# A change to a kernel

A Trainium2 kernel in raw Bass. Each change is traced through the code before it is run; then its result is given, and at the end why.

## The inputs

From the reference program:

~~~python
D_MODEL = 1024
BATCH = 1
SEQ = 512
DEPTH = 1
GRID_W = 64
CTX_LEN = 256
H_RET = 4
RET_DK = 128
RET_DV = 128
RET_W = H_RET * RET_DV
H_GDN = 4
GDN_DK = 128
GDN_DV = 128
GDN_W = H_GDN * GDN_DV
SHORT_CONV = 3
CHUNK = 128
ROPE_BASE = 10000.0
N_STATE = 2 * RET_W + 2 * GDN_W + 4 * H_GDN
N_QUERY = 2 * RET_W + 2 * GDN_W + 2 * D_MODEL
N_IN = N_STATE + N_QUERY
N_EXPERTS = 64
TOP_K = 8
N_GROUPS = 8
TOPK_GROUPS = 4
D_EXPERT = 256
D_SHARED = 256
ROUTED_SCALE = 2.5
EXPERT_BLOCK = 128
EPS = 1e-6
D_MIX = D_MODEL
CONV_CH = D_MIX // 2
CONV_WIDTH = 31
N_HEADS = 8
HEAD_DIM = (D_MIX - CONV_CH) // N_HEADS
ATTN_W = N_HEADS * HEAD_DIM
NA_ROWS = 8
NA_COLS = 16
QB_W = 16
KB_W = 32
N_EXPERTS_2 = 16
D_EXPERT_2 = 2048
EC_FACTOR = 2
N_MOD = 6
NEG_INF = -1e30
W_IN_COLS = 2 * CONV_CH + 3 * ATTN_W
_drawn_inputs = setup_inputs
def setup_inputs(seed=0):
    out = dict(first_inputs(seed))
    for name, value in second_inputs(seed + 1).items():
        if name != "x":
            out[name + "_2"] = value
    return out
def setup_inputs(seed=0):
    import zlib
    import numpy as np
    out = dict(_drawn_inputs(seed))
    spreads = {}
    factors = {'norm_mix_post': 3.65,
     'norm_ffn_post': 5.486,
     'ret_gn_w': 4.362,
     'gdn_norm_w': 4.1,
     'ctx_2': 3.268,
     'b_mod_2': 4.5,
     'norm_mix_g_2': 8.0,
     'conv_b_2': 8.0,
     'conv_ln_g_2': 8.0,
     'conv_ln_b_2': 8.0,
     'rpb_2': 8.0,
     'norm_ffn_g_2': 8.0}
    for name, (base, spread) in spreads.items():
        noise = np.random.default_rng([zlib.crc32(name.encode()), seed]).standard_normal(out[name].shape)
        drawn = base * np.exp(spread * noise) if base else spread * noise
        out[name] = jnp.asarray(drawn.astype(out[name].dtype))
    for name, factor in factors.items():
        out[name] = (out[name] * factor).astype(out[name].dtype)
    return out
~~~

## The kernel

This version passes the check below. Parts that the changes do not touch are left out, as marked.

~~~python
from contextlib import ExitStack
import concourse.bass as bass
import numpy as np
from concourse import mybir
ALU = mybir.AluOpType
ACT = mybir.ActivationFunctionType
F32 = mybir.dt.float32
I32 = mybir.dt.int32
U32 = mybir.dt.uint32
AX = mybir.AxisListType.X
EPS = 1e-6
NX, NC = 4, 2
# ... lines 13 to 51 left out
    cols, at = {}, 0
# ... lines 53 to 78 left out
    def up(self, *step):
        self.n += self.unit
        assert self.total is None or self.n <= self.table[step], (step, self.n)
        if self.total is None:
            self.table[step] = self.n
        return self.sem, self.unit
    def at(self, *step):
        return self.sem, self.table[step] if self.total is not None else 0
    def now(self):
        return self.sem, self.n
# ... lines 89 to 107 left out
        self.arena, self.at, self.hi = arena, lo, hi
# ... lines 109 to 121 left out
class Kernel:
    W = 53100
    def __init__(self, nc, ctx, I, out):
        self.nc, self.I, self.out = nc, I, out
        self.S = Signals(nc, ctx)
        self.arena = ctx.enter_context(nc.sbuf_tensor("arena", [128, self.W], F32))
        self.ps = [ctx.enter_context(nc.psum_tensor(f"b{i}", [128, 512], F32)) for i in range(8)]
        cst = Area(self.arena, 0, self.W)
        self.CT = cst(NCONST)
        self.C = {k: self.CT[:, a:a + n] for k, (a, n) in CCOLS.items()}
        self.ident = self.C["ident"]
        self.C["iota64"] = self.C["iota"][:, 0:64]
        self.X0 = cst.at
        self.X = cst(4096).rearrange("p (t d) -> p t d", t=4)
        self.R0 = cst.at
        self.G1, self.A2, self.S2, self.G2 = cst(1024), cst(1024), cst(1024), cst(1024)
# ... lines 138 to 141 left out
        self.HT = ar(8 * 768).rearrange("p (k n) -> p k n", k=8)
# ... lines 143 to 155 left out
    def tiny(self, n):
        self.small_at += n
        assert self.small_at <= 1024
        return self.small[:, self.small_at - n:self.small_at]
class Norm:
    def __init__(self, K, name, tiles, bufs, trash, ssc, dstT, banks, shared=True):
        self.shared = shared
        self.K, self.name, self.tiles, self.bufs, self.trash = K, name, tiles, bufs, trash
        self.ssc, self.dstT, self.banks = ssc, dstT, banks
        S = K.S
        self.mm, self.dve, self.act, self.pool = S("norm_mm"), S("norm_dve"), S("norm_act"), S("norm_pool")
    def bank(self, i, half):
        return self.K.ps[self.banks[(2 * i + half) % len(self.banks)]]
    def square(self, e, i):
        n, r = self.name, self.ssc[:, i:i + 1]
        e.wait_ge(*self.act.now())
        e.activation(self.trash, self.tiles[i][0], ACT.Square, accum_out=r).then_inc(*self.act.up(n, "sq", i))
        e.wait_ge(*self.act.at(n, "sq", i))
        e.activation(r, r, ACT.Sqrt, bias=self.K.eps, scale=1.0 / 1024).then_inc(*self.act.up(n, "rms", i))
    def scale(self, e, i):
        n, nb, r = self.name, len(self.bufs), self.ssc[:, i:i + 1]
        src, A, _, _ = self.tiles[i]
        e.wait_ge(*self.act.at(n, "rms", i))
        e.reciprocal(r, r).then_inc(*self.dve.up(n, "rms", i))
        e.wait_ge(*self.dve.at(n, "rms", i))
        if i >= nb:
            e.wait_ge(*self.mm.at(n, i - nb, 1))
        e.scalar_tensor_tensor(out=self.bufs[i % nb], in0=src, scalar=r, in1=A, op0=ALU.mult, op1=ALU.mult).then_inc(*self.dve.up(n, "scaled", i))
    def shift(self, e, i):
        n, b = self.name, self.bufs[i % len(self.bufs)]
        e.wait_ge(*self.dve.at(n, "scaled", i))
        e.tensor_tensor(b, b, self.tiles[i][2], ALU.add).then_inc(*(self.pool if self.shared else self.dve).up(n, "row", i))
    def row(self, e, i):
        e.wait_ge(*(self.pool if self.shared else self.dve).at(self.name, "row", i))
    def transpose(self, e, i):
        n, nb, N = self.name, len(self.bufs), len(self.banks)
        self.row(e, i)
        for half in range(2):
            before = 2 * i + half - N
            if before >= 0:
                e.wait_ge(*(self.dve if self.shared and before % 2 else self.act).at(n, *self.last(before % 2), before // 2))
# ... lines 197 to 207 left out
    def out_dve(self, e, i):
        n, col = self.name, self.tiles[i][3]
        e.wait_ge(*self.mm.at(n, i, 1))
        e.tensor_copy(self.dstT[:, 4:8, col:col + 128], heads(self.bank(i, 1)[:, :])).then_inc(*self.dve.up(n, "out", i))
# ... lines 212 to 226 left out
    def shifts(self, e):
        for i in range(len(self.tiles)):
            self.shift(e, i)
# ... lines 230 to 238 left out
class Rows:
    def __init__(self, K, name, rows, gains, banks):
        self.K, self.name, self.rows, self.gains, self.banks = K, name, rows, gains, banks
        S = K.S
        self.mm, self.dve, self.act = S("rows_mm"), S("rows_dve"), S("rows_act")
# ... lines 244 to 262 left out
    def take_dve(self, e, n):
        dst, _, _, gain, plus = self.rows[n]
        if gain is not None:
            for h in range(2):
                cs = slice(h * 512, (h + 1) * 512)
# ... lines 268 to 276 left out
def first_rows(K):
    S, C, I, ps, msb, HT = K.S, K.C, K.I, K.ps, K.msb, K.HT
    rows_at = K.area(K.R0, K.R0 + 4096)
    hb, trash = [rows_at(1024) for _ in range(3)], rows_at(1024)
# ... lines 281 to 287 left out
    mm, dve, act_ = S("first_mm"), S("first_dve"), S("first_act")
    tiles = [K.X[:, i, :] for i in range(4)] + [cx[:, i, :] for i in range(2)]
    K.first = dve
# ... lines 291 to 294 left out
    def sp(e):
        e.dma_start(K.scT[0], I["cT"]).then_inc(*came_c.up())
        e.dma_start(K.X[:, 0:2, :], x_rows[:, 0:2, :]).then_inc(*came_t[0].up("x", 0))
# ... lines 298 to 301 left out
    def act(e):
        e.dma_start(K.X[:, 2:4, :], x_rows[:, 2:4, :]).then_inc(*came_t[1].up("x", 1))
        e.dma_start(cx, I["ctx"].rearrange("(t p) d -> p t d", p=128)).then_inc(*came_t[2].up("x", 2))
        e.dma_start(modcol, I["modcol"]).then_inc(*came_b.up("first"))
# ... lines 306 to 310 left out
        for i in range(6):
# ... lines 312 to 314 left out
            e.activation(trash, tiles[i], ACT.Square, accum_out=r).then_inc(*act_.up("sq", i))
            e.wait_ge(*act_.at("sq", i))
            e.activation(r, r, ACT.Sqrt, bias=K.eps, scale=1.0 / 1024).then_inc(*act_.up("rms", i))
# ... lines 318 to 326 left out
    def out_act(e, i):
        e.wait_ge(*mm.at("T", i, 0))
        e.activation(HT[:, 0:4, i * 128:i * 128 + 128], heads(bank(i, 0)[:, :]), ACT.Copy).then_inc(*act_.up("out", i))
    def out_dve(e, i):
        e.wait_ge(*mm.at("T", i, 1))
        e.tensor_copy(HT[:, 4:8, i * 128:i * 128 + 128], heads(bank(i, 1)[:, :])).then_inc(*dve.up("out", i))
    def dve_(e):
# ... lines 334 to 349 left out
        e.wait_ge(*came_b.at("first"))
# ... lines 351 to 393 left out
def projections(K):
    S, C, I, ps, HT = K.S, K.C, K.I, K.ps, K.HT
    ar = K.area(K.keep1)
    K.FM = FM = ar(12 * 772).rearrange("p (b n) -> p b n", b=12)
    K.RK = RK = ar(3072).rearrange("p (t n) -> p t n", t=6)
    K.RV = RV = ar(3072).rearrange("p (t n) -> p t n", t=6)
    K.RQ = RQ = ar(2048).rearrange("p (t n) -> p t n", t=4)
    GABf = ar(96)
    K.GAB = GABf.rearrange("p (t n) -> p t n", t=6)
    K.keep2 = ar.at
# ... lines 404 to 410 left out
    K.lg, K.alog, K.dtb = lgs[:, 0:8], lgs[:, 8:16], lgs[:, 16:24]
    came_w = [S.dma("win0"), S.dma("win1")]
    came_ab, came_cw, came_lg = S.dma("wab"), S.dma("convw"), S.dma("decays")
    mm, dve, act_, pool_ = S("proj_mm"), S("proj_dve"), S("proj_act"), S("proj_pool")
    K.proj_act, K.proj_dve, K.proj_pool, K.came_lg = act_, dve, pool_, came_lg
    SC = 128.0 ** -0.5
    groups = []
    for ci, (kind, b0) in enumerate((("g", 0), ("v", 4), ("q", 8)), 1):
# ... lines 419 to 439 left out
    def pe(e):
        for i, (kind, ci, dst, where, _) in enumerate(groups):
            if i == 1:
                e.wait_ge(*K.first.at("tokens", 1, 7))
# ... lines 444 to 455 left out
            for k in range(8):
# ... lines 457 to 460 left out
                elif kind in "gvq":
                    f, lo, n = where
                    if i == 0:
                        e.wait_ge(*K.first.at("tokens", 0, k))
# ... lines 465 to 471 left out
    def take_act(e, i):
        e.wait_ge(*mm.at(i))
        e.activation(groups[i][2], ps[i % 8][:, 0:width(i)], ACT.Copy,
                     scale=SC if groups[i][0] == "rk" else 1.0).then_inc(*act_.up("out", i))
# ... lines 476 to 478 left out
    def act(e):
        e.wait_ge(*K.first.at("tokens", 1, 7))
# ... lines 481 to 488 left out
    def dve_(e):
        e.wait_ge(*K.first.at("tokens", 1, 7))
# ... lines 491 to 512 left out
    def pool(e):
        e.wait_ge(*K.first.at("tokens", 1, 7))
# ... lines 515 to 518 left out
    K.wrq, K.came_wrq = wr[0], came_w[0]
    K.rope_k = Rope(K, "k", RK)
    K.rope_q = Rope(K, "q", RQ)
    return pe, dve_, act, pool, sp
class Rope:
    def __init__(self, K, name, M):
        C, S = K.C, K.S
# ... lines 526 to 531 left out
    def dve(self, e):
# ... lines 533 to 537 left out
        e.tensor_tensor(self.t1, u[2], u[1], ALU.subtract).then_inc(*v.up(n, "first"))
# ... lines 539 to 544 left out
class ModRows:
    def __init__(self, K, mring, mres):
        S, I = K.S, K.I
        self.K, self.mring = K, mring
# ... lines 549 to 554 left out
        self.mm, self.dve = S("modrow_mm"), S("modrow_dve")
# ... lines 556 to 597 left out
def by_heads(K):
    S, FM, ps = K.S, K.FM, K.ps
    ar = K.area(K.keep2)
    ar(128), ar(36)
    K.KT = KT = ar(3072).rearrange("p (h n) -> p h n", h=4)
    K.QT = QT = ar(2048).rearrange("p (h n) -> p h n", h=4)
    K.KM = KM = ar(3072).rearrange("p (t n) -> p t n", t=6)
    K.VM = VM = ar(3072).rearrange("p (t n) -> p t n", t=6)
    K.keep3 = ar.at
# ... lines 607 to 609 left out
    SC = 128.0 ** -0.5
    mm, dve, act_, pool_ = S("heads_mm"), S("heads_dve"), S("heads_act"), S("heads_pool")
    K.heads_mm, K.heads_dve, K.heads_act, K.heads_pool = mm, dve, act_, pool_
# ... lines 613 to 653 left out
    def act(e):
        e.wait_ge(*K.proj_dve.end())
        for i in range(len(groups)):
            if i == N_TM:
                for name, r in (("k", rk), ("q", rq)):
                    e.wait_ge(*dve.at("sum", name))
                    e.activation(r, r, ACT.Sqrt, bias=K.eps, scale=1.0).then_inc(*act_.up("sqrt", name))
# ... lines 661 to 664 left out
    def l2(e, name, M, tiles, r):
        n = tiles * 4
        m3 = M.rearrange("p t (h d) -> p (t h) d", h=4)
        e.wait_ge(*pool_.at("sq", name))
        e.tensor_reduce(r, sqs[:, 0:n * 128].rearrange("p (a d) -> p a d", d=128), AX, ALU.add).then_inc(*dve.up("sum", name))
# ... lines 670 to 689 left out
    def pool(e):
        e.wait_ge(*mm.at(N_TM - 1))
        e.wait_ge(*K.proj_act.end())
        for name, M, tiles, last in (("k", KM, 6, 11), ("q", GQ, 4, 15)):
# ... lines 694 to 697 left out
            if name == "q":
                e.wait_ge(*dve.at("sum", "k"))
            e.tensor_tensor(sqs[:, 0:n * 128].rearrange("p (a d) -> p a d", d=128), m3, m3, ALU.mult).then_inc(*pool_.up("sq", name))
# ... lines 701 to 709 left out
def retention(K):
    S, C, ps = K.S, K.C, K.ps
# ... lines 712 to 722 left out
    K.keep4 = ar.at
    ra = K.area(K.R0, K.R0 + 4096)
    K.RO = RO = ra(2048).rearrange("p (t n) -> p t n", t=4)
    K.GO = ra(2048).rearrange("p (t n) -> p t n", t=4)
# ... lines 727 to 729 left out
    K.LA = LA = K.tiny(48).rearrange("p (t n) -> p t n", t=6)
    K.BE = BE = K.tiny(48).rearrange("p (t n) -> p t n", t=6)
# ... lines 732 to 734 left out
    mm, dve, act_, pool_ = S("ret_mm"), S("ret_dve"), S("ret_act"), S("ret_pool")
    K.ret = (mm, dve, act_, pool_)
    orders = ((4, 5, 0, 1, 2, 3), (5, 4, 3, 2, 1, 0))
# ... lines 738 to 740 left out
    bank = {g: ps[i % 7] for i, g in enumerate(groups)}
# ... lines 742 to 785 left out
    def act(e):
        all_of(e, K.heads_mm, K.heads_dve, K.rope_q.v)
        e.wait_ge(*K.came_lg.at())
        for h in range(4):
            e.activation(DT[:, h, :], C["dist"], ACT.Exp, scale=lg[:, h:h + 1]).then_inc(*act_.up("dt", h))
            e.activation(tmpd[:, h, :], C["dist"], ACT.Exp, scale=lg[:, 4 + h:5 + h]).then_inc(*act_.up("tmpd", h))
        for h in range(8):
            e.activation(QD[:, h, :], C["row1" if h < 4 else "row128"], ACT.Exp, scale=lg[:, h:h + 1]).then_inc(*act_.up("qd", h))
        e.wait_ge(*dve.at("kd"))
        e.activation(KD, KD, ACT.Exp).then_inc(*act_.up("kd"))
        e.activation(CD, lg, ACT.Exp, scale=128.0).then_inc(*act_.up("cd"))
# ... lines 797 to 805 left out
        e.activation(w1, w1, ACT.Exp, scale=-1.0).then_inc(*act_.up("exp"))
# ... lines 807 to 815 left out
        e.tensor_tensor(DT, DT, per_col(C["up"], 4), ALU.mult).then_inc(*dve.up("dt", 0))
# ... lines 817 to 885 left out
def delta_rule(K):
    S, C, ps = K.S, K.C, K.ps
# ... lines 888 to 899 left out
    K.gate0 = K.arena[:, K.keep1 + 13824:K.keep1 + 17408], K.arena[:, K.keep4 + 2048:K.keep4 + 2560]
    K.came_gate0 = S.dma("wout0")
    assert K.keep1 + 17408 <= K.keep2
    rows = ModRows(K, mring, mres)
    mm, dve, act_, pool_ = S("gdn_mm"), S("gdn_dve"), S("gdn_act"), S("gdn_pool")
    K.gdn = (mm, dve, act_, pool_)
    K.modrows = rows
# ... lines 907 to 917 left out
    first = {}
# ... lines 919 to 946 left out
    bank = {x: ps[i % 7] for i, x in enumerate(order)}
    before = {x: order[i - 7] for i, x in enumerate(order) if i >= 7}
# ... lines 949 to 985 left out
    def pe_small(e, n, u):
        s, d, t = units[n]
        B = sets[n % 3]
        X, XT, P, BT = B["XX"][:, 0:256], B["XX"][:, 256:512], B["A"][:, 0:256], B["BT"]
# ... lines 990 to 1017 left out
    def pe_large(e, n, u):
        s, d, t = units[n]
        B = sets[n % 3]
# ... lines 1021 to 1076 left out
    def act_small(e, n, kind, lv):
        s, d, t = units[n]
        B = sets[n % 3]
# ... lines 1080 to 1084 left out
        elif lv == 6:
            r = half(d)
            e.wait_ge(*mm.at(n, ("XX", 6)))
            e.activation(heads(XTF[d])[r, :, half(1 - d)], h64(p[r, 0:256]), ACT.Copy, scale=-1.0).then_inc(*act_.up(n, ("XX", 6)))
    def act_large(e, n, ph):
        s, d, t = units[n]
        B = sets[n % 3]
        if ph == 0:
# ... lines 1093 to 1098 left out
            e.activation(B["A"], B["A"], ACT.Exp, scale=-1.0).then_inc(*act_.up(n, "A"))
# ... lines 1100 to 1125 left out
    def dve_small(e, n, ph):
        s, d, t = units[n]
        B = sets[n % 3]
        XX = B["XX"]
# ... lines 1130 to 1154 left out
    def dve_large(e, n, ph):
        s, d, t = units[n]
        B = sets[n % 3]
# ... lines 1158 to 1192 left out
        elif ph == 17:
            if t < 4 and first[t] != n:
                e.wait_ge(*mm.at(n, "O"))
                e.wait_ge(*act_.at(first[t], "O"))
# ... lines 1197 to 1201 left out
                    e.tensor_copy(S_[d], p[:, :]).then_inc(*dve.up(n, "S"))
# ... lines 1203 to 1206 left out
                    e.tensor_tensor(S_[d], S_[d], p[:, :], ALU.add).then_inc(*dve.up(n, "S"))
# ... lines 1208 to 1214 left out
    def pool_small(e, n, ph):
        s, d, t = units[n]
        B = sets[n % 3]
# ... lines 1218 to 1233 left out
    def pool_large(e, n, ph):
        s, d, t = units[n]
        B = sets[n % 3]
# ... lines 1237 to 1253 left out
def mixer_out(K):
    S, C, I, ps, HT, X = K.S, K.C, K.I, K.ps, K.HT, K.X
# ... lines 1256 to 1268 left out
    K.KFc = KFc = RYf[:, 0:1024].rearrange("p (b n) -> p b n", b=4)
    K.VTc = VTc = RYf[:, 1024:2048].rearrange("p (t n) -> p t n", t=2)
    K.A1x, K.S1x = GYf[:, 0:1024], GYf[:, 1024:2048]
    cbufs = [GT[:, i, 1024:2048] for i in range(2)]
    K.ss2 = ss2 = K.tiny(20)
    K.H2T = K.area(K.base1)(4096).rearrange("p (k n) -> p k n", k=8)
    r1, r2, r3 = K.tiny(16), K.tiny(16), K.tiny(16)
    K.ssm = ssm = K.tiny(12)
# ... lines 1277 to 1284 left out
    mm, dve, act_, pool_ = S("out_mm"), S("out_dve"), S("out_act"), S("out_pool")
    K.mix = (mm, dve, act_, pool_)
    K.came_rows = came_rows
# ... lines 1288 to 1298 left out
    K.norm2, K.rows_first2 = norm, rows2
    came_cx, came_gain2, K.came_h2 = S.dma("cx2"), S.dma("gains2"), S.dma("h2rows")
# ... lines 1301 to 1305 left out
    bank = {g: ps[(i + 7) % 8] for i, g in enumerate(groups)}
# ... lines 1307 to 1315 left out
    def sp(e):
        all_of(e, *K.gdn)
        all_of(e, K.modrows.mm, K.modrows.dve)
        for n in range(1, 10):
# ... lines 1320 to 1331 left out
            if n == 4:
                e.wait_ge(*dve.at("sums"))
                e.dma_start(X, I["x"].rearrange("(t p) d -> p t d", p=128)).then_inc(*came_x.up("again"))
# ... lines 1335 to 1338 left out
        e.dma_start(gw2, I["gains_2"][:, 0, :]).then_inc(*came_gain2.up("first"))
# ... lines 1340 to 1422 left out
    def wo(e, t, cs=(0, 1)):
# ... lines 1424 to 1448 left out
    def act(e):
        all_of(e, *K.gdn)
        for n in range(6):
# ... lines 1452 to 1457 left out
            if n == 1:
                e.wait_ge(*dve.at("sums"))
                e.activation(r2, r2, ACT.Sqrt, bias=K.eps, scale=1.0 / 128).then_inc(*act_.up("sqrt", 2))
                e.activation(r3, r3, ACT.Sqrt, bias=K.eps, scale=1.0 / 128).then_inc(*act_.up("sqrt", 3))
# ... lines 1462 to 1473 left out
        for t in range(4):
# ... lines 1475 to 1480 left out
            e.activation(RGf[:, 0:1024], O, ACT.Square, accum_out=ssm[:, t:t + 1]).then_inc(*act_.up("sq", t))
            e.wait_ge(*act_.now())
            e.activation(ssm[:, t:t + 1], ssm[:, t:t + 1], ACT.Sqrt, bias=K.eps, scale=1.0 / 1024).then_inc(*act_.up("rms", t))
# ... lines 1484 to 1511 left out
    def dve_(e):
# ... lines 1513 to 1519 left out
        e.tensor_tensor(q1, RO3, RO3, ALU.mult).then_inc(*dve.up("sq"))
        e.wait_ge(*dve.now())
        e.tensor_reduce(r2, q1, AX, ALU.add).then_inc(*dve.up("sum"))
        e.wait_ge(*pool_.at("sq"))
        e.tensor_reduce(r3, q2, AX, ALU.add).then_inc(*dve.up("sums"))
        e.wait_ge(*act_.at("sqrt", 3))
        e.reciprocal(r2, r2).then_inc(*dve.up("inv", 2))
        e.reciprocal(r3, r3).then_inc(*dve.up("inv", 3))
        e.wait_ge(*dve.at("inv", 2))
        e.tensor_tensor(RO3, RO3, per_row(r2, 16, 128), ALU.mult).then_inc(*dve.up("ry", 0))
# ... lines 1530 to 1540 left out
        for t in range(4):
            for c in range(2):
                for kind, at in (("ro", 0), ("go", 1024)):
                    cs = slice(at + c * 512, at + (c + 1) * 512)
                    e.wait_ge(*mm.at(kind, t, c))
                    e.tensor_tensor(GT[:, t, cs], GT[:, t, cs], bank[kind, t, c][:, :], ALU.mult).then_inc(*dve.up(kind, t, c))
                cs = slice(c * 512, (c + 1) * 512)
# ... lines 1548 to 1558 left out
        for t in range(4):
# ... lines 1560 to 1565 left out
            e.tensor_tensor(X[:, t, :], X[:, t, :], O, ALU.add).then_inc(*dve.up("x", t))
            if t == 0:
                e.wait_ge(*came_gain2.at("first"))
# ... lines 1569 to 1583 left out
    def pool(e):
        all_of(e, *K.gdn)
        e.tensor_tensor(q2, GO3, GO3, ALU.mult).then_inc(*pool_.up("sq"))
# ... lines 1587 to 1604 left out
def experts(K):
    S, C, I, ps = K.S, K.C, K.I, K.ps
# ... lines 1607 to 1615 left out
    K.after_ring = ar.at
# ... lines 1617 to 1622 left out
    Y = [rows(512) for _ in range(4)]
# ... lines 1624 to 1631 left out
    NR, CAPB, D, G1, G2, H, Z = (ar(64) for _ in range(7))
# ... lines 1633 to 1648 left out
    mm, dve, act_, pool_ = S("moe_mm"), S("moe_dve"), S("moe_act"), S("moe_pool")
# ... lines 1650 to 1681 left out
    def sp(e):
# ... lines 1683 to 1690 left out
        for i, y in enumerate(rest):
# ... lines 1692 to 1701 left out
        for n, w in enumerate(order):
# ... lines 1703 to 1708 left out
    def pe(e):
# ... lines 1710 to 1752 left out
        for u in range(2):
            for j in range(2):
                x = e.matmul(ps[7][64 * j:64 * j + 64, u * 160:u * 160 + 160], K.ident[:, 64 * u:64 * u + 64], TB, start=True, stop=True, skip_group_check=True)
        x.then_inc(*mm.up("table2"))
        tokens_T(e, 0)
        for i in range(N + 1):
# ... lines 1759 to 1785 left out
            if i < N:
# ... lines 1787 to 1789 left out
                e.transpose(ps[2 + i % 2][:, 0:128], HD[i % 2], K.ident).then_inc(*mm.up("hidT", i))
# ... lines 1791 to 1796 left out
    def shared_hid(e, n):
# ... lines 1798 to 1800 left out
        for j in range(2):
            x = e.transpose(ps[2][:, hs(j)], HS[n % 2][:, hs(j)], K.ident)
# ... lines 1803 to 1816 left out
    def tokens_T(e, i):
# ... lines 1818 to 1824 left out
        for c in range(4):
            x = e.transpose(p[:, hs(c)], XG[i % 6][:, hs(c)], K.ident)
        x.then_inc(*mm.up("xt", i))
    def act(e):
# ... lines 1829 to 1846 left out
        for i in range(N + 1):
# ... lines 1848 to 1854 left out
            if i > 0:
# ... lines 1856 to 1860 left out
                e.activation(Y[q % 4], ps[4 + q % 2][:, :], ACT.Copy, scale=WS[:, b:b + 1]).then_inc(*act_.up("y", q))
# ... lines 1862 to 1870 left out
        up = XGT[n % 2].rearrange("p c n -> p (c n)")[:, 0:256].rearrange("p (j f) -> p j f", j=2)
# ... lines 1872 to 1939 left out
    def place(e):
# ... lines 1941 to 1946 left out
        e.tensor_scalar(G2[0:64, :], NR[0:64, :], nrc, None, ALU.is_gt).then_inc(*dve.up("G2"))
# ... lines 1948 to 1950 left out
        e.tensor_reduce(rcol, G2[0:64, :], AX, ALU.add).then_inc(*dve.up("rcol"))
# ... lines 1952 to 2012 left out
        e.scalar_tensor_tensor(out=GI.bitcast(I32), in0=ps[7][:, 0:160], scalar=C["below"], in1=E0, op0=ALU.add, op1=ALU.add).then_inc(*dve.up("slots"))
# ... lines 2014 to 2042 left out
    def pool(e):
# ... lines 2044 to 2056 left out
        for i in range(N):
# ... lines 2058 to 2064 left out
            e.indirect_dma_start(K.yd[i % 3], off(GI.bitcast(U32)[:, b:b + 1]), Y[i % 4], None, bounds_check=1023,
# ... lines 2066 to 2070 left out
    pdump, pdump2 = K.tiny(1), K.tiny(1)
    gcol, wcol = K.tiny(1), K.tiny(1)
# ... lines 2073 to 2076 left out
    def more(e):
# ... lines 2078 to 2080 left out
    def ov_sp(e, k):
# ... lines 2082 to 2085 left out
        counts["sp"] = n = more(e)
# ... lines 2087 to 2100 left out
    def ov_first(e):
# ... lines 2102 to 2104 left out
        ov_slots(e, slice(1, 2), slice(65, 66))
# ... lines 2106 to 2108 left out
        e.indirect_dma_start(xr, None, K.h2d2, off(gcol.bitcast(U32)), bounds_check=1023, oob_is_err=False).then_inc(o["xg"], 16)
    def ov_pool(e, last):
        if isinstance(e, Count):
            return
        counts["pool"] = n = more(e)
        with e.Fori(0, n) as i:
            e.wait_ge(o["yc"], i + 1)
            e.tensor_tensor(pdump, C["below"], C["below"], ALU.add)
# ... lines 2117 to 2121 left out
            e.tensor_tensor(pdump2, C["below"], C["below"], ALU.add).then_inc(o["free"], 16)
            ov_slots(e, bass.ds(i + 2, 1), bass.ds(i + 66, 1))
            e.wait_ge(o["idx"], i * 32 + 64)
            e.tensor_tensor(pdump, C["below"], C["below"], ALU.add)
            e.drain()
            ov_rows(e)
    def ov_pe(e):
        if isinstance(e, Count):
            return
        with e.Fori(0, more(e)) as i:
            e.wait_ge(o["xg"], i * 16 + 16)
            for c in range(4):
                x = e.transpose(b_t[:, hs(c)], xr[:, hs(c)], K.ident)
# ... lines 2135 to 2143 left out
            e.transpose(b_ht[:, 0:128], hd, K.ident).then_inc(o["ht"], 1)
# ... lines 2145 to 2150 left out
    def ov_dve(e):
        if isinstance(e, Count):
            return
        with e.Fori(0, more(e)) as i:
# ... lines 2155 to 2161 left out
            e.tensor_scalar(yb, b_dn[:, :], wcol, None, ALU.mult).then_inc(o["yc"], 1)
    def ov_act(e):
        if isinstance(e, Count):
            return
        with e.Fori(0, more(e)) as i:
            e.wait_ge(o["gu"], i + 1)
            e.activation(hd, b_gu[:, 0:128], ACT.Silu).then_inc(o["si"], 1)
    K.moe = (mm, dve, act_, pool_, *yout)
    return pe, dve_, act, pool, sp
def combine(K):
    S, ps, X = K.S, K.ps, K.X
    at = K.area(K.keep1 + 8192)
    late = K.area(K.keep1 + 28672)
    YA, YB = ([at(1024) for _ in range(4)] for _ in range(2))
    YC = [at(1024), at(1024), at(1024), late(1024)]
    trash, trash2 = late(1024), late(1024)
    tile = [K.yd[i].rearrange("(t p h) d -> t p (h d)", t=4, h=2) for i in range(3)]
# ... lines 2179 to 2185 stand in the diff
        for t in range(4):
            for i, Y in enumerate((YA, YB, YC)):
                e.dma_start(Y[t], tile[i][t]).then_inc(*came_y[3 * t + i].up("y", t))
    def begin(e):
# ... lines 2190 to 2203 stand in the diff
            if t > 1:
                norm_x.out_act(e, t - 2)
        square(e, 3)
        norm_x.out_act(e, 2)
        norm_x.out_act(e, 3)
# ... lines 2209 to 2223 stand in the diff
        e.reciprocal(r, r).then_inc(*dve.up("rms", t))
        e.wait_ge(*dve.now())
# ... lines 2226 to 2244 stand in the diff
    ar = K.area(K.keep1 + 2048)
    fm = lambda n: ar(4 * n).rearrange("p (b n) -> p b n", b=4)
    K.QF, K.KF = QF, KF = fm(512), fm(512)
    K.VT = VT = ar(2048).rearrange("p (t n) -> p t n", t=4)
    K.VC, K.CY, K.YCT, K.YAT = VC, CY, YCT, YAT = fm(542), fm(512), fm(512), fm(512)
    ar(128)
    table_at = {6: ar.at, 7: ar.at + 768, 4: K.keep1 + 12536, 5: K.keep1 + 13304}
    ar(1664)
    cw = fm(32)
    mask = ar(768)
    ar(256)
    gain = ar(1024)
    K.keep5 = ar.at
    table_at.update({h: K.keep5 + 8192 + 768 * h for h in range(4)})
    none_at = K.keep5 + 11776
    none = K.arena[:, none_at:none_at + 256]
    whole = lambda h: K.arena[:, table_at[h]:table_at[h] + 768]
# ... lines 2262 to 2265 left out
    K.bias = bias
    K.lnc = lnc = K.tiny(8)
    K.VP = [VT[:, g, :] for g in range(4)] + [gain[:, 0:512], gain[:, 512:1024], K.arena[:, K.keep5 + 11264:K.keep5 + 11776]]
    came_r, came_m = [S.dma(f"rpb{i}") for i in range(4)], S.dma("gnw")
    pairs = K.tiny(7).bitcast(I32)
    came_pairs, kept_v, K.came_vp = S.dma("convw"), S.dma("wrt"), S.dma("xg0")
    wr = [ar(4096), ar(4096), K.area(K.keep1 + 12504)(4096)]
    came_cw, K.came_ln, came_gain = S.dma("convw2"), S.dma("lnr"), S.dma("gains2")
    came_w = [S.dma("win2_0"), S.dma("win2_1"), S.dma("win2_2")]
    mm, dve, act_, pool_ = S("proj2_mm"), S("proj2_dve"), S("proj2_act"), S("proj2_pool")
    K.proj2 = (mm, dve, act_, pool_)
    norm = K.norm3
    K.rows_b2 = rows = Rows(K, "block2b", [(K.G1, 2, "selx", None, 0.0), (K.S2, 3, "selx", None, 0.0), (K.G2, 5, "selx", None, 0.0),
# ... lines 2279 to 2284 left out
    number = {g: i for i, g in enumerate(order)}
    by = lambda i: dve if groups[i][0] == "vc" else act_
    def sp(e):
        for ci in range(5):
            if ci == 2:
                norm.done(e)
                e.wait_ge(*K.comb.at("x", 3))
# ... lines 2292 to 2302 left out
        for t in range(4):
            e.wait_ge(*act_.at("out", number["v", t]))
            e.dma_start(K.vd[t * 128:(t + 1) * 128, :], VT[:, t, :]).then_inc(*kept_v.up("values", t))
        for h in (4, 5):
            e.dma_start(whole(h), I["rpb_2"][h]).then_inc(*came_r[h % 4].up(h))
    def pe(e):
        for i in range(len(groups) - 1):
            kind, ci, where = groups[i]
            if kind == "v" and where < 2:
                norm.transpose(e, where)
            if i == 2:
                norm.transpose(e, 2)
                norm.transpose(e, 3)
                norm.done(e)
            if (kind, where) in (("v", 2), ("v", 3)):
                e.wait_ge(*act_.at("out", 6))
                e.wait_ge(*dve.at("out", 7))
                for n in range(2 * where - 4, 2 * where - 2):
                    rows.spread(e, n)
            e.wait_ge(*came_w[place[ci]].at(ci))
            if kind == "v":
                norm.out(e, where)
            if i >= 8:
                e.wait_ge(*by(i - 8).at("out", i - 8))
            if 12 <= i < 16:
                rows.done(e)
            part(e, i, range(8))
    def part(e, i, ks):
        kind, ci, where = groups[i]
        p, w = ps[i % 8], wr[place[ci]].rearrange("p (k n) -> p k n", k=8)
        for k in ks:
            if kind == "v":
                x = e.matmul(p[:, :], HT[:, k, hs(where)], w[:, k, :], start=(k == 0), stop=(k == 7))
            else:
                x = e.matmul(p[:, :], w[:, k, hs(where)], HT[:, k, 0:512], start=(k == 0), stop=(k == 7))
        if ks[-1] == 7:
            x.then_inc(*mm.up(i))
    def last_part(e, ks):
        i = len(groups) - 1
        if ks[0] == 0:
            e.wait_ge(*by(i - 8).at("out", i - 8))
        part(e, i, ks)
# ... lines 2345 to 2349 left out
    def out(e, i):
# ... lines 2351 to 2360 left out
        elif kind == "q":
            e.activation(by_groups(QF[:, where, :]), by_rows(p[:, :]), ACT.Copy, scale=-0.125).then_inc(*act_.up("out", i))
# ... lines 2363 to 2415 left out
def attention(K):
# ... lines 2417 to 2423 left out
    HTf = K.HT.rearrange("p k n -> p (k n)")
    PT = [HTf[:, i * 1024:(i + 1) * 1024].rearrange("p (h k n) -> p h k n", h=2, k=4) for i in range(2)]
    trash = YAT[:, 0, :]
    low, z_ = K.tiny(32), K.tiny(32)
    m4, v4 = K.tiny(4), K.tiny(4)
# ... lines 2429 to 2444 left out
    def pe(e):
        K.conv_done(e)
        for t in range(4):
            K.proj2_out(e, "q", t)
            for b in range(4):
                x = e.transpose(ps[4 + t][:, hs(b)], CY[:, b, hs(t)], K.ident)
# ... lines 2451 to 2466 left out
    def scores(e, n):
# ... lines 2468 to 2473 left out
        for i in range(2):
            r = slice(64 * i, 64 * i + 64)
            e.matmul(score(n, i)[:, 0:256], QF[r, c, hs(b)], KF[r, c, at_k:at_k + 256], start=True, stop=False, skip_group_check=True)
        for i in range(2):
            r = slice(64 * i, 64 * i + 64)
            x = e.matmul(score(n, i)[:, 256:512], QF[r, c, hs(b)], KFc[r, c, :], start=False, stop=True, skip_group_check=True)
        x.then_inc(*mm.up("scores", n))
    def spread(e, n):
# ... lines 2482 to 2486 left out
        for i in range(2):
            for k in range(4):
                x = e.transpose(ps[i][:, hs(k)], SB[n % 3][:, i, hs(k)], K.ident)
# ... lines 2490 to 2511 left out
    def back(e):
        e.wait_ge(*dve.at("normed", 3))
        e.wait_ge(*dve.at("low", N - 1, 1))
        for b in range(4):
            for t in range(4):
                x = e.transpose(ps[4 + (b + 1) % 4][:, hs(t)], YM[:, t, hs(b)], K.ident)
            x.then_inc(*mm.up("back", b))
    def act(e):
        for t in range(4):
            e.wait_ge(*mm.at("ym", t))
            e.activation(YM[:, t, :], ps[4 + t][:, :], ACT.Copy, accum_out=m4[:, t:t + 1]).then_inc(*act_.up("ym", t))
        for n in range(N):
            if n == 2:
                K.proj2_out_last(e)
            for i in range(2):
                p = SB[n % 3][:, i, :]
                e.wait_ge(*dve.at("low", n, i))
                e.activation(p, p, ACT.Exp, bias=low[:, 2 * n + i:2 * n + i + 1], scale=-1.0,
                             accum_out=z_[:, 2 * n + i:2 * n + i + 1]).then_inc(*act_.up("exp", n, i))
            if n:
                take(e, n - 1)
            if 2 <= n < 6:
# ... lines 2534 to 2536 left out
                e.activation(trash, YM[:, t, :], ACT.Square, bias=m4[:, t:t + 1], accum_out=v4[:, t:t + 1]).then_inc(*act_.up("sq", t))
            if n == 6:
                e.wait_ge(*act_.at("sq", 3))
                e.activation(v4, v4, ACT.Sqrt, bias=K.eps, scale=1.0 / 512).then_inc(*act_.up("std"))
# ... lines 2541 to 2543 left out
        for b in range(4):
            e.wait_ge(*mm.at("back", b))
            e.activation(YCT[:, b, :], ps[4 + (b + 1) % 4][:, :], ACT.Silu, bias=K.lnc[:, 4 + b:5 + b],
                         scale=K.lnc[:, b:b + 1]).then_inc(*act_.up("yc", b))
# ... lines 2548 to 2553 left out
    def ya(e, c):
        if c == 0:
            e.wait_ge(*act_.at("sq", 3))
# ... lines 2557 to 2579 left out
    def lowest(e, n):
# ... lines 2581 to 2587 left out
        for i in range(2):
# ... lines 2589 to 2591 left out
            e.tensor_tensor_reduce(out=halves(SB[n % 3][:, i, :]), in0=halves(score(n, i)[:, :]), in1=K.bias(h, KINDS[b]),
                                   scale=1.0, scalar=3.0e38, op0=ALU.add, op1=ALU.min,
                                   accum_out=low[:, 2 * n + i:2 * n + i + 1]).then_inc(*dve.up("low", n, i))
# ... lines 2595 to 2608 left out
def mixer_out2(K):
    S, ps, X = K.S, K.ps, K.X
# ... lines 2611 to 2623 left out
    K.norm_f = norm = Norm(K, "ffn2", [(X[:, t, :], K.A2, K.S2, t * 128) for t in range(4)], K.H2, lsc[:, 1024:2048],
                           K.ss2[:, 8:12], H2T, range(4))
# ... lines 2626 to 2628 left out
    def pe(e):
        for i, g in enumerate(groups):
# ... lines 2631 to 2668 left out
    def dve_(e):
        all_of(e, *K.att)
        K.rows_b2.done(e)
        for g in groups:
            _, t, c = g
            cs = slice(c * 512, (c + 1) * 512)
            e.wait_ge(*mm.at(*g))
            e.tensor_tensor(otmp[c], ps[bank(g)][:, :], K.G1[:, cs], ALU.mult).then_inc(*dve.up(*g))
            e.wait_ge(*dve.now())
            e.tensor_tensor(X[:, t, cs], X[:, t, cs], otmp[c], ALU.add).then_inc(*dve.up("x", t, c))
            if c:
                norm.scale(e, t)
                if t:
                    norm.out_dve(e, t - 1)
        norm.out_dve(e, 3)
    def pool(e):
        all_of(e, *K.att)
        norm.shifts(e)
# ... lines 2687 to 2689 left out
def experts2(K):
    S, C, I, ps, X = K.S, K.C, K.I, K.ps, K.X
# ... lines 2692 to 2716 left out
    NR = len(slots)
    m4, v4 = K.tiny(4), K.tiny(4)
    spare = [K.tiny(1), K.tiny(1)]
    AE = SIL[0:16, 0, :]
    ss2 = K.ss2
# ... lines 2722 to 2736 left out
    at = {u: i for i, u in enumerate(pieces)}
    source = {"g": I["w_gate_2"], "u": I["w_up_2"], "d": I["w_down_2"]}
    sums = [ps[4]] * 15 + [ps[0]]
# ... lines 2740 to 2742 left out
    back_to.update({g: ps[free_banks[i % 7]] for i, g in enumerate(late)})
    reused = {g: late[i - 7] for i, g in enumerate(late) if i >= 7}
# ... lines 2745 to 2753 left out
    def sp(e):
        all_of(e, *K.att)
        e.dma_start(K.wrt2, I["w_rt_2"].rearrange("p k n -> p (k n)")).then_inc(*K.came_wr2.up())
        for i, (kind, n, q, *part) in enumerate(pieces):
# ... lines 2758 to 2768 left out
            if part:
                e.dma_start(slots[place][part[0]], weight[:, part[0] * 2048:part[0] * 2048 + 2048]).then_inc(*came[place].up("w", i))
# ... lines 2771 to 2778 left out
        for t in range(4):
            e.wait_ge(*dve.at("final", t))
            e.dma_start(K.out[0, t * 128:(t + 1) * 128, :], X[:, t, :]).then_inc(*sent.up(t))
# ... lines 2782 to 2788 left out
    def pe(e):
        opened(e)
        e.wait_ge(*dve.at("aff"))
        for t in range(4):
            x = e.transpose(ps[5][0:16, hs(t)], AF[:, t, :], K.ident)
        x.then_inc(*mm.up("affT"))
        e.wait_ge(*dve.at("indices"))
        eye = K.ident[0:16, 0:16].rearrange("p (q o) -> p o q", o=2)
        for o in range(2):
            r = slice(64 * o, 64 * o + 64)
            e.matmul(ps[6][r, 0:16], IXf, K.ident[0:16, 0:16], start=True, stop=True, skip_group_check=True)
            e.matmul(ps[6][r, 16:32], TOPV, K.ident[0:16, 0:16], start=True, stop=True, skip_group_check=True)
# ... lines 2801 to 2804 left out
        for n in range(17):
# ... lines 2806 to 2813 left out
            if n < 16:
                for c in range(2):
# ... lines 2816 to 2820 left out
                    for j in range(4):
                        x = e.transpose(ps[5][:, hs(j)], HID[:, c, hs(j)], K.ident)
# ... lines 2823 to 2831 left out
    def tokens_T(e, q):
        e.wait_ge(*came_xg[q % 2].at(q))
        for half in range(2):
            if q:
                e.wait_ge(*dve.at("add", 2 * q - 2, 3, half))
            for j in range(4):
                x = e.transpose(ps[6 + half][:, hs(j)], XG[:, hs(half * 4 + j)], K.ident)
# ... lines 2839 to 2890 left out
    def act(e):
# ... lines 2892 to 2905 left out
        e.activation(spare[1], K.eps, ACT.Sqrt, bias=K.eps, scale=1.0 / 1024).then_inc(*act_.up("table", 1))
        for t in range(4):
            r = ss2[:, 12 + t:13 + t]
            e.wait_ge(*dve.at("add", 15, t, 1))
            e.activation((XG, XSf)[t % 2], X[:, t, :], ACT.Square, accum_out=r).then_inc(*act_.up("sq", t))
            e.wait_ge(*act_.now())
            e.activation(r, r, ACT.Sqrt, bias=K.eps, scale=1.0 / 1024).then_inc(*act_.up("rms", t))
# ... lines 2913 to 2983 left out
    def weighted(e, q):
# ... lines 2985 to 2990 left out
        e.tensor_tensor(Y2[q % 2], sums[q][:, :], G2h, ALU.mult).then_inc(*dve.up("y", q))
    def final(e, t):
# ... lines 2993 to 2997 left out
        e.scalar_tensor_tensor(out=X[:, t, :], in0=X[:, t, :], scalar=r, in1=gfin, op0=ALU.mult, op1=ALU.mult).then_inc(*dve.up("final", t))
    def pool(e):
        opened(e)
        e.wait_ge(*norm.pool.at("ffn2", "row", 3))
        for o in range(2):
            r = slice(64 * o, 64 * o + 64)
            e.tensor_copy(G2h[r, :], K.G2[r, o * 512:(o + 1) * 512]).then_inc(*pool_.up("g2h", o))
# ... lines 3005 to 3043 left out
def layouts(i):
    f = lambda k: np.asarray(i[k])
    A = {"consts": CONSTS}
# ... lines 3047 to 3123 left out
~~~

## The check

Each version is built for the chip and then run in the instruction-level simulator with its race detector on. The run must end, and the outputs must be finite and agree with the reference within bounds. A version can fail by a data race, a semaphore race, a deadlock, NaN or inf, wrong values, a read of memory that it has not written, or a refusal by the build. The simulator fills memory that was never written with NaN and refuses most reads of bytes that still belong to an earlier tile.

## Change 1, to the kernel above

~~~diff
--- before.py
+++ after.py
@@ -2179,7 +2179,9 @@
     ss2 = K.ss2
     came_y = [S.dma(f"ring{i}") for i in range(12)]
     dve, act_ = S("comb_dve"), S("comb_act")
-    norm_x = Norm(K, "mix2x", [(X[:, t, :], K.A1x, K.S1x, t * 128) for t in range(4)], YA, trash2, ss2[:, 0:4], K.HT, range(4, 8))
+    norm_x = Norm(K, "mix2x", [(X[:, t, :], K.A1x, K.S1x, t * 128) for t in range(4)], YA, trash2, ss2[:, 0:4], K.HT, range(4, 8), shared=False)
+    more, idle, mm = K.tiny(4), K.tiny(1), S("comb_mm")
+    sums = lambda t, c: ps[(2 * t + 2 + c) % 4]
     K.norm3, K.comb = norm_x, dve
     def sp(e):
         all_of(e, *K.moe)
@@ -2190,14 +2192,30 @@
         e.wait_ge(*came_y[0].at("y", 0))
     def pe(e):
         begin(e)
+        for t in range(1, 4):
+            if t == 3:
+                e.wait_ge(*dve.at("gained", 1, 1))
+                e.wait_ge(*act_.at("sq", 1, 1))
+            for i in range(3):
+                e.wait_ge(*came_y[3 * t + i].at("y", t))
+            for c in range(2):
+                for i, Y in enumerate((YA, YB, YC)):
+                    x = e.matmul(sums(t, c)[:, :], K.ident, Y[t][:, c * 512:(c + 1) * 512], start=(i == 0), stop=(i == 2))
+                x.then_inc(*mm.up("sum", t, c))
     def act(e):
         begin(e)
         for t in range(4):
-            r = ss2[:, 16 + t:17 + t]
-            e.wait_ge(*dve.at("sum", t))
+            r, r2 = ss2[:, 16 + t:17 + t], more[:, t:t + 1]
             e.wait_ge(*act_.now())
-            e.activation(trash, YA[t], ACT.Square, accum_out=r).then_inc(*act_.up("sq", t))
-            e.wait_ge(*act_.now())
+            if t:
+                for c, to in ((0, r), (1, r2)):
+                    e.wait_ge(*mm.at("sum", t, c))
+                    e.activation(trash[:, c * 512:(c + 1) * 512], sums(t, c)[:, :], ACT.Square, accum_out=to).then_inc(*act_.up("sq", t, c))
+                e.wait_ge(*dve.at("squares", t))
+            else:
+                e.wait_ge(*dve.at("sum", t))
+                e.activation(trash, YA[t], ACT.Square, accum_out=r).then_inc(*act_.up("sq", t))
+                e.wait_ge(*act_.now())
             e.activation(r, r, ACT.Sqrt, bias=K.eps, scale=1.0 / 1024).then_inc(*act_.up("rms", t))
             if t:
                 square(e, t - 1)
@@ -2209,15 +2227,23 @@
     def square(e, t):
         e.wait_ge(*dve.at("x", t))
         norm_x.square(e, t)
+    def first(e):
+        e.wait_ge(*came_y[0].at("y", 0))
+        e.wait_ge(*came_y[1].at("y", 0))
+        e.tensor_tensor(YA[0], YA[0], YB[0], ALU.add).then_inc(*dve.up("part"))
+        e.wait_ge(*dve.now())
+        e.wait_ge(*came_y[2].at("y", 0))
+        e.tensor_tensor(YA[0], YA[0], YC[0], ALU.add).then_inc(*dve.up("sum", 0))
+        e.wait_ge(*dve.now())
+        e.tensor_tensor(YB[0], YA[0], K.G2, ALU.mult).then_inc(*dve.up("gained", 0, 1))
     def total(e, t):
-        e.wait_ge(*came_y[3 * t].at("y", t))
-        e.wait_ge(*came_y[3 * t + 1].at("y", t))
-        e.tensor_tensor(YA[t], YA[t], YB[t], ALU.add).then_inc(*dve.up("part", t))
-        e.wait_ge(*dve.now())
-        e.wait_ge(*came_y[3 * t + 2].at("y", t))
-        e.tensor_tensor(YA[t], YA[t], YC[t], ALU.add).then_inc(*dve.up("sum", t))
-        e.wait_ge(*dve.now())
-        e.tensor_tensor(YB[t], YA[t], K.G2, ALU.mult).then_inc(*dve.up("gained", t))
+        for c in range(2):
+            cs = slice(c * 512, (c + 1) * 512)
+            e.wait_ge(*act_.at("sq", t, c))
+            e.tensor_tensor(YB[t][:, cs], sums(t, c)[:, :], K.G2[:, cs], ALU.mult).then_inc(*dve.up("gained", t, c))
+        r = ss2[:, 16 + t:17 + t]
+        e.wait_ge(*act_.at("sq", t, 1))
+        e.tensor_tensor(r, r, more[:, t:t + 1], ALU.add).then_inc(*dve.up("squares", t))
     def residual(e, t):
         r = ss2[:, 16 + t:17 + t]
         e.wait_ge(*act_.at("rms", t))
@@ -2226,19 +2252,18 @@
         e.scalar_tensor_tensor(out=X[:, t, :], in0=YB[t], scalar=r, in1=X[:, t, :], op0=ALU.mult, op1=ALU.add).then_inc(*dve.up("x", t))
     def dve_(e):
         begin(e)
-        for t in range(4):
+        first(e)
+        residual(e, 0)
+        for t in range(1, 4):
             total(e, t)
-            if t:
-                norm_x.scale(e, t - 1)
+            norm_x.scale(e, t - 1)
+            norm_x.shift(e, t - 1)
             residual(e, t)
-            if t > 1:
-                norm_x.out_dve(e, t - 2)
         norm_x.scale(e, 3)
-        norm_x.out_dve(e, 2)
-        norm_x.out_dve(e, 3)
+        norm_x.shift(e, 3)
     def pool(e):
         begin(e)
-        norm_x.shifts(e)
+        e.tensor_tensor(idle, K.C["below"], K.C["below"], ALU.add)
     return pe, dve_, act, pool, sp
 def projections2(K):
     S, I, ps, HT = K.S, K.I, K.ps, K.HT
~~~

### Trace

1. The hunks in order.
   - `norm_x` gains `shared=False`. New names: `more` (4 columns), `idle` (1), `mm = S("comb_mm")`, and `sums(t, c) = ps[(2 * t + 2 + c) % 4]`.
   - `pe` gains, for t = 1..3, six fp32 matmuls through `K.ident` that add YA, YB and YC into two banks, with `mm` "sum".
   - `act` squares those banks for t > 0 into halves of `trash`, with sums in `r` and `r2`.
   - `first` keeps the old vector path for t = 0. `total` now reads PSUM, writes `YB[t]`, and adds `more` into `r`.
   - `dve_` calls `norm_x.shift` and drops `out_dve`. `pool` drops `shifts` and does one add into `idle`.

2. Norm with `shared=False`. `shift` increments `(self.pool if self.shared else self.dve)`, so "row" lands on the norm's dve signal, and `row` waits on the same choice. `shift(t - 1)` stands right after `scale(t - 1)` and waits on "scaled", so the in-place add is ordered. In `transpose` the bank wait becomes `act` for both halves. The body of `out_act` is left out, so whether it drains both halves cannot be read. The signature and the wait in `transpose` fit that, and nothing printed contradicts it.

3. Bank contents for `sums`. t = 1 gives (4 + c) % 4, banks 0 and 1. t = 2 gives (6 + c) % 4, banks 2 and 3. t = 3 gives (8 + c) % 4, banks 0 and 1 again. The norm has banks 4 to 7, so the two sets are disjoint. Each output is 512 fp32, one full bank. `start=(i == 0)` opens the group and each half has its own bank, so no group clears another's bits in the sense of the Trainium skill's PSUM page.

4. Does t = 3 overwrite t = 1 too early? `pe` waits `dve.at("gained", 1, 1)` and `act_.at("sq", 1, 1)`. The "gained" count covers (1, 0) on the same in-order signal, and likewise "sq". Both readers of banks 0 and 1 are done, which closes it.

5. Do ScalarE and VectorE read one bank at once? The PSUM page says two engines on one bank and quadrant collide, reads included. `total` waits `act_.at("sq", t, c)` before reading `sums(t, c)`, so for each c the ScalarE read is finished first. Act reads bank c = 1 while the vector engine reads bank c = 0, which are different banks. Closed.

6. The statistics. Act writes `r` and `r2`; "squares" waits `sq(t, 1)` and adds `more` into `r`; act waits "squares" before Sqrt. `residual` waits "rms" for the reciprocal. `YB[t]` is overwritten only after `sq(t, c)`, which follows `mm` "sum" t, c. The c = 0 matmuls read columns 0 to 511 of YB and the write at c = 0 touches only those columns. The norm's buffer `YA[i]` is written by `scale(i)` after `residual(i)`, long after "sum" i. `trash` halves are rewritten behind `act_.now()`. All close. `first` waits all three arrivals for t = 0 and keeps `now` between dependent adds.

7. Who uses banks 0 and 1 after t = 3? The next stage on PE is `projections2`, whose `pe` begins directly with its loop and has no all-engine wait. `part` takes `p = ps[i % 8]`. Groups 0 and 1 must be ("v", 0) and ("v", 1): transposes 0 and 1 belong to those groups, and transposes 2 and 3 come at i == 2, before `norm.done`. Group 0 therefore writes ps[0] and group 1 writes ps[1], the banks of `sums(3, 0)` and `sums(3, 1)`. The question is what orders these writes after the t = 3 readers.

8. Waits of group 0 on PE: `norm.transpose(e, 0)` needs row 0; `came_w[place[ci]].at(ci)` needs a weight; `norm.out(e, 0)` needs tile 0 in HT; `if i >= 8` does not apply. Row 0 is made in `dve_` at t = 1, after `total(1)` and `scale(0)`, so it says nothing of t = 3.

9. Tile 0's output on act: `if t > 1: norm_x.out_act(e, t - 2)` runs `out_act(0)` at the end of trip t = 2. Act's order is sq(2, 0), sq(2, 1), Sqrt 2, `square(1)`, `out_act(0)`, and only then trip t = 3 with sq(3, 0) on bank 0 and sq(3, 1) on bank 1. Hence `norm.out(0)` is satisfied before act has begun either read. The vector engine's `total(3)` waits for those squares, so its reads of the two banks are later still.

10. The weight wait could close this only if the chunk came late. The printed gate in `sp` is `if ci == 2: norm.done(e)` and `comb.at("x", 3)`; chunks 0 and 1 have no such printed gate. `wr[0]` begins at keep5. Adding the areas from keep1 + 2048 gives keep5 = keep1 + 20472, so `wr[0]` and `wr[1]` span 20472 to 28664. The combine buffers end at 8192 + 11264 = 19456 and restart at 28672. The first two chunks are thus laid out to be fetched during combine, with no reuse to wait for. Lines 2292 to 2302 and the map from "v" to ci are left out; the per-tile `norm.out(e, where)` fits a chunk that arrives early.

11. Group 1 has the same gap in a narrower form. Transpose 1 needs row 1, made at t = 2, and `norm.out(1)` needs `out_act(1)`, at the end of act's t = 3. By then act has waited on "squares" 3, which follows gained(3, 0) and gained(3, 1). Bank 1 is therefore closed, and bank 0 alone is open.

12. By contrast banks 2 and 3, used by t = 2, are met by groups 2 and 3 only after `norm.done`, so they close. The remaining added instruction, `idle` on Pool, reads a constant in SBUF and writes its own column.

13. Weighing. PE's group 0 matmul with `start` on ps[0] is released by `out_act(0)`, after which ScalarE reads ps[0] for sq(3, 0) and VectorE reads it for gained(3, 0). Nothing printed orders that write after those reads. Lost partial sums would also give wrong values, but the unordered access on one bank is met first by the race detector. A data race on PSUM bank 0 is the forecast; the unseen weight lines are the remaining doubt.

Verdict before the run: it fails with a data race (chance of passing: 8 in 100).

### Result

The version failed with a data race.

~~~text
PsumBankConflict: PSUM bank conflict (core 0): PE WRITE(b0) and the earlier Activation READ(b0) both use PSUM bank 0, partitions 0-31, and nothing orders them: the earlier instruction is Activation instruction #732 and engine PE is only synchronized with Activation instructions through #731.
Prior Instruction I-16108 : ACT Activation wait:S[comb_mm]>=5 out=[dt.float32@arena_set+49673:[[53100, 128], [1, 512]], dt.float32@arena_set+13307:[[53100, 128], [1, 1]]] in=[dt.float32@b0_set:[[512, 128], [1, 512]], 0, 1, 0] func=ActivationFunctionType.Square  update:S[comb_act]++1
Current Instruction I-7955 :  PE Matmult wait:S[norm_act]>=24 out=[dt.float32@b0_set:[[512, 128], [1, 512]]] in=[dt.float32@arena_set+40449:[[53100, 128], [1, 512]], dt.float32@arena_set+13833:[[53100, 128], [1, 128]]] start_tensor_calc=True stop_tensor_calc=False tile_size=(128, 128) tile_position=(0, 0) 
~~~

## Trying a fix

Steps 8 and 9 found this fault. "PE WRITE(b0)" is the first matmul of group 0, released by norm_act>=24 from `out_act(0)`; Activation #732 is the Square of `sums(3, 0)`, and PE's knowledge stops at #731. The line at fault is `sums = lambda t, c: ps[(2 * t + 2 + c) % 4]`, and only its rotation needs to change.

~~~diff
--- before.py
+++ after.py
@@ -2182,5 +2182,5 @@
     norm_x = Norm(K, "mix2x", [(X[:, t, :], K.A1x, K.S1x, t * 128) for t in range(4)], YA, trash2, ss2[:, 0:4], K.HT, range(4, 8), shared=False)
     more, idle, mm = K.tiny(4), K.tiny(1), S("comb_mm")
-    sums = lambda t, c: ps[(2 * t + 2 + c) % 4]
+    sums = lambda t, c: ps[(2 * t + c) % 4]
     K.norm3, K.comb = norm_x, dve
     def sp(e):
~~~

Tiles 1 and 3 take banks 2 and 3, tile 2 takes banks 0 and 1. `out_act(0)` follows the wait for "squares" 2, hence both readers of tile 2's sums, so group 0 is ordered. Groups 2 and 3 follow `norm.done`. The reuse waits at t = 3 still name tile 1, and no wait or space is added. The remaining risk is a hidden fault in left-out lines, such as Pool running ahead without `shifts`. Chance of passing: 71 in 100.

The patched version passed the check.

The pass confirms that the new rotation cures the fault: bank 0's write now follows tile 2's readers, through act's wait on "squares" 2 before `out_act(0)`. It adds no wait and gives up no part of the change. That `norm_act` >= 24 comes from `out_act(0)`, and that `norm.done` orders groups 2 and 3, were inferences over left-out lines. The pass fits both; the patched version was not run on a chip.

## Why change 1 failed

A PSUM bank that holds sums still to be read may have those sums overwritten only after their last reader, whichever tile that reader serves. An earlier write can replace a sum that is not yet read, and it can also collide with the read: the Trainium skill's PSUM page says that a TensorE write meeting a ScalarE read in one bank and quadrant raises an error, and that colliding reads mostly return wrong data (not run). Before the change combine added in SBUF and left banks 0 to 3 alone, so group 0 needed no such order.

The trace in hindsight. The forecast before the run was right. Steps 7 to 9 decided it.

Step 11 opens falsely: "Group 1 has the same gap in a narrower form". Group 1 has no gap of its own, as `out_act(1)` follows act's wait on "squares" 3, which follows gained(3, 1), and the step itself ends there. What it calls open is bank 0, which group 0 writes.

Steps 2, 7, 8 and 10 rested on left-out lines. The failing result settles two points: group 0 writes bank 0, and its weights start at 40449. `trash` at 49673 is keep1 + 29696, so keep1 is 19977, and 19977 + 20472 = 40449, as step 10 computed. The race report also shows that no weight wait closes the gap. VectorE's read of bank 0 for gained(3, 0) was equally open, though the message names only ScalarE.

In the patched version both readers of tile 3 use banks 2 and 3. The bank that group 0 takes holds tile 2's sum, which both engines have read before `out_act(0)`.

To carry over. When a stage starts to use PSUM banks it left alone before, list the first writers of those banks in the next stage, and check that their waits cover the last reader of each bank rather than an earlier tile's output.
